# A change to a kernel

A Trainium2 kernel in Tile for eight cores. Each change is traced through the code before it is run; then its result is given, and at the end why.

## The inputs

From the reference program:

~~~python
D_MODEL = 1024
BATCH = 1
SEQ = 2048
DEPTH = 1
D_DN = 512
DN_HEADS = 4
DN_HEAD_DIM = 128
CONV_WIDTH = 4
CHUNK = 64
D_ATT = 512
ATT_HEADS = 8
ATT_HEAD_DIM = 64
DILATED_PATTERNS = ((128, 1), (512, 4), (2048, 16))
N_BUCKETS = 32
MAX_DISTANCE = 2048
D_MIX = D_DN + D_ATT
D_IN = 4 * D_DN + 2 * DN_HEADS + 4 * D_ATT
EPS = 1e-6
kernel_name = "hybrid_deltanet_dilated_attention_layer"
_drawn_inputs = setup_float32
def setup_float32(seed: int = 0) -> dict:
    key = jax.random.key(0)
    ks = jax.random.split(key, 11)
    x = jax.random.normal(ks[0], (BATCH, SEQ, D_MODEL), jnp.float32)
    norm_w = 1.0 + 0.1 * jax.random.normal(ks[1], (DEPTH, D_MODEL), jnp.float32)
    w_in = jax.random.normal(ks[2], (DEPTH, D_MODEL, D_IN), jnp.float32) * (D_MODEL ** -0.5)
    conv_w = jax.random.normal(ks[3], (DEPTH, CONV_WIDTH, 3 * D_DN), jnp.float32) * (CONV_WIDTH ** -0.5)
    a_log = jnp.log(jax.random.uniform(ks[4], (DEPTH, DN_HEADS), jnp.float32, minval=1.0, maxval=16.0))
    dt = jnp.exp(jax.random.uniform(ks[5], (DEPTH, DN_HEADS), jnp.float32,
                                    minval=math.log(1e-3), maxval=math.log(1e-1)))
    dt_bias = dt + jnp.log(-jnp.expm1(-dt))
    dn_norm_w = 1.0 + 0.1 * jax.random.normal(ks[6], (DEPTH, DN_HEAD_DIM), jnp.float32)
    q_norm_w = 1.0 + 0.1 * jax.random.normal(ks[7], (DEPTH, ATT_HEAD_DIM), jnp.float32)
    k_norm_w = 1.0 + 0.1 * jax.random.normal(ks[8], (DEPTH, ATT_HEAD_DIM), jnp.float32)
    rel_bias = 0.5 * jax.random.normal(ks[9], (ATT_HEADS, N_BUCKETS), jnp.float32)
    w_out = jax.random.normal(ks[10], (DEPTH, D_MIX, D_MODEL), jnp.float32) * (D_MIX ** -0.5)
    return {"x": x, "norm_w": norm_w, "w_in": w_in, "conv_w": conv_w, "a_log": a_log,
            "dt_bias": dt_bias, "dn_norm_w": dn_norm_w, "q_norm_w": q_norm_w,
            "k_norm_w": k_norm_w, "rel_bias": rel_bias, "w_out": w_out}
def setup_float32(seed=0):
    import zlib
    import numpy as np
    out = dict(_drawn_inputs(seed))
    spreads = {}
    factors = {'q_norm_w': 8.0, 'k_norm_w': 8.0}
    for name, (base, spread) in spreads.items():
        noise = np.random.default_rng([zlib.crc32(name.encode()), seed]).standard_normal(out[name].shape)
        drawn = base * np.exp(spread * noise) if base else spread * noise
        out[name] = __import__('jax').numpy.asarray(drawn.astype(out[name].dtype))
    for name, factor in factors.items():
        out[name] = (out[name] * factor).astype(out[name].dtype)
    return out
def setup_inputs():
    return {k: jnp.asarray(v).astype(jnp.bfloat16) for k, v in setup_float32(0).items()}
~~~

## The kernel

This version passes the check below. Parts that the changes do not touch are left out, as marked.

~~~python
import math
import numpy as np
import ml_dtypes
from concourse import mybir
import concourse.bass as bass
from concourse.kernels.custom_comms.mesh import (
    tile_mesh_allgather_device,
    tile_mesh_alltoall_device,
)
from concourse.replica_groups import get_cc_xor_peer_info
BF = mybir.dt.bfloat16
F32 = mybir.dt.float32
A = mybir.AluOpType
AF = mybir.ActivationFunctionType
AX = mybir.AxisListType
ET = mybir.EngineType
G8 = [list(range(8))]
NEG = -1.0e30
DBG = False
def input_shard_spec():
    return {}
def _t5_bucket(dist):
    max_exact = 16
    d = np.maximum(dist, 1).astype(np.float64)
    large = max_exact + (np.log(d / max_exact) / math.log(2048 / max_exact) * 16).astype(np.int32)
    large = np.minimum(large, 31)
    return np.where(dist < max_exact, dist, large).astype(np.int32)
def _consts():
    i = np.arange(128)
    I, J = i[:, None], i[None, :]
    parts = {}
    parts["ident"] = (I == J) * 1.0
    parts["nident"] = (I == J) * -1.0
    parts["flip"] = (I + J == 127) * 1.0
# ... lines 35 to 82 left out
    odd = np.repeat((np.arange(8) % 2).astype(np.float32)[:, None], 128, 1)
    return big, offs, oh, flag, odd
def kernel(tc, ins, outs):
    nc = tc.nc
    V, S_, T_, P_ = nc.vector, nc.scalar, nc.tensor, nc.gpsimd
# ... lines 88 to 92 left out
    bias_d = nc.dram_tensor("bias_skew", [1, 6 * 384], BF)
# ... lines 94 to 96 left out
    qn_w, kn_w = ins["q_norm_w"][0], ins["k_norm_w"][0]
    from contextlib import ExitStack
    with ExitStack() as es:
        pool = es.enter_context(tc.sbuf_pool(name="main", bufs=1))
# ... lines 101 to 107 left out
        def pa(shape, dt=F32):
            return pp.tile(shape, dt, tag="a", bufs=4, name="pa")
        def pd(shape, dt=F32):
            return pp.tile(shape, dt, tag="d", bufs=4, name="pd")
        dbg_n = [0]
        def dbg(name, ap):
            if not DBG:
                return
            sh = list(ap.shape)
            d = nc.dram_tensor("dbg_" + name, sh, ap.dtype)
            nc.sync.dma_start(out=d[tuple(slice(None) for _ in sh)], in_=ap)
        pid = nc.sync.partition_id()
        pidv = nc.vector.partition_id()
        x_sb = s1.tile([128, 2, 1024], BF, name="x_sb")
        xr = pool.tile([128, 2, 1024], BF, name="xr")
        x_h = s1.tile([4, 1024], BF, name="x_h")
        flag = pool.tile([128, 1], F32, name="flag")
        V.memset(flag[:], 0.0)
        crow = s1.tile([128, 128], BF, name="crow")
        V.memset(crow[:], 0.0)
        relb = pool.tile([33, 1], BF, name="relb")
        V.memset(relb[:], 1.0)
        odd = pool.tile([128, 1], F32, name="odd")
        NW, DNW, QNW, KNW = 48, 56, 57, 58
        for t in range(2):
            nc.sync.dma_start(out=x_sb[:, t], in_=x_in[bass.ds(pid * 256 + 128 * t, 128), :])
        cb = pool.tile([128, big.shape[1]], BF, name="cb")
        S_.dma_start(out=cb[:, 0:128], in_=big_d[:, 0:128])
        S_.dma_start(out=crow[0:48, :], in_=conv_w.rearrange("t (c p) -> (t c) p", p=128))
        S_.dma_start(out=crow[NW:NW + 8, :], in_=norm_w.rearrange("(c p) -> c p", p=128))
        S_.dma_start(out=crow[DNW:DNW + 1, :], in_=dn_w.unsqueeze(0))
        S_.dma_start(out=cb[:, 128:], in_=big_d[:, 128:])
        nc.sync.dma_start(out=x_h[:], in_=x_in[bass.ds(((pid + 7) & 7) * 256 + 252, 4), :])
        nc.sync.dma_start(out=flag[0:4], in_=flag_d[bass.ds(pid, 1), :].rearrange("o c -> c o"))
        def C(k):
            o, n = offs[k]
            return cb[:, o:o + n]
        alog = pool.tile([128, 8], BF, name="alog")
        for j in range(2):
# ... lines 147 to 150 left out
        oh = s1b.tile([33, 6 * 384], BF, name="oh")
        wr = w_in.rearrange("(k p) c -> p k c", p=128)
        w_ba = s1.tile([128, 8, 8], BF, name="w_ba")
        W = {}
        for nm, c0 in (("q", 0), ("k", 512), ("v", 1024), ("z", 1536), ("ga", 3592), ("av", 3080), ("aq", 2056), ("ak", 2568)):
            W[nm] = (s1b if nm[0] in "agz" else s1).tile([128, 8, 512], BF, name="w_" + nm)
# ... lines 157 to 165 left out
        kc = pool.tile([128, 8], F32, name="kc")
# ... lines 167 to 170 left out
        EPS, ONE, ZERO = kc[:, 0:1], kc[:, 3:4], kc[:, 4:5]
        ss = pool.tile([128, 3], F32, name="ss")
        V.memset(ss[:], 1.0)
        hT = s1b.tile([128, 8, 260], BF, name="hT")
        cols = pool.tile([128, 64], F32, name="cols")
        dg = s1.tile([128, 48, 128], BF, name="dg")
        sendA = s1.tile([128, 8, 528], BF, name="sendA")
        recvA = pool.tile([128, 8, 528], BF, name="recvA")
        sendV = s1.tile([128, 8, 256], BF, name="sendV")
        recvV = pool.tile([128, 8, 256], BF, name="recvV")
        sendZ = s1b.tile([128, 8, 256], BF, name="sendZ")
        recvZ = pool.tile([128, 8, 256], BF, name="recvZ")
        sendB = s1b.tile([128, 8, 256], BF, name="sendB")
        recvB = pool.tile([128, 8, 256], BF, name="recvB")
        sendQ = s1b.tile([64, 8, 256], BF, name="sendQ")
        sendK = s1b.tile([64, 8, 256], BF, name="sendK")
        Qa = pool.tile([128, 2048], BF, name="Qa")
        Ka = pool.tile([128, 2048], BF, name="Ka")
        idn = C("ident")
        rhsF = [pool.tile([128, 8, 128], BF, name=f"rhsF{k}") for k in range(2)]
        for k in range(2):
            P_.tensor_copy(rhsF[k][0:64], C("gsel")[0:64].unsqueeze(2).to_broadcast([64, 8, 128]))
        LT = pool.tile([128, 3, 128], BF, name="LT")
# ... lines 194 to 196 left out
        pm12 = pool.tile([128, 2], F32, name="pm12")
        P_.tensor_copy(pm12[:], C("pm12"))
        with tc.manual_schedule(engines={ET.Activation}):
            S_.preload_act_table_set("natural_log_exp_and_others")
            j0 = s1.tile([128, 1024], BF, name="j0")
            for t in range(2):
                S_.activation(j0[:], x_sb[:, t], AF.Square, accum_out=ss[:, t:t + 1])
            j3 = s1.tile([4, 1024], BF, name="j3")
            V.tensor_tensor(j3[:], x_h[:], x_h[:], A.mult)
            V.reduce_sum(ss[0:4, 2:3], j3[:], axis=AX.X)
            rs = pool.tile([128, 3], F32, name="rs")
            S_.activation(rs[:], ss[:], AF.Ln, bias=EPS, scale=1.0 / 1024)
            S_.activation(rs[:], rs[:], AF.Exp, scale=-0.5)
            pc = pd([128, 128], BF)
            T_.transpose(pc[:], crow[:], idn)
            V.tensor_copy(cols[:], pc[:, 0:64])
            xs = s1.tile([128, 2, 1024], BF, name="xs")
            xhs = s1.tile([4, 1024], BF, name="xhs")
            with tc.high_priority():
# ... lines 216 to 219 left out
                for g in range(4):
                    ph = (pd if g % 2 else pa)([128, 2, 260], BF)
                    for j in range(2):
                        ct = slice((2 * g + j) * 128, (2 * g + j) * 128 + 128)
                        for t in range(2):
                            T_.transpose(ph[:, j, 4 + 128 * t:132 + 128 * t], xs[:, t, ct], idn)
                        T_.transpose(ph[:, j, 0:4], xhs[:, ct], idn[0:4, 0:4])
                    for j in range(2):
                        kt = 2 * g + j
                        sc = cols[:, NW + kt:NW + kt + 1]
                        if g % 2:
                            S_.activation(hT[:, kt], ph[:, j], AF.Copy, scale=sc)
                        else:
                            V.tensor_scalar(hT[:, kt], ph[:, j], sc, None, A.mult)
            ea = pool.tile([128, 4], F32, name="ea")
            S_.activation(ea[:], alog[:, 0:4], AF.Exp)
            for c in range(8):
                for tap in range(4):
                    i = 12 * tap + c
                    e = (0, 1, 2, 1)[tap]
                    if e == 0:
                        S_.activation(dg[:, i], idn, AF.Copy, scale=cols[:, i:i + 1])
                    else:
                        (V if e == 1 else P_).tensor_scalar(dg[:, i], idn, cols[:, i:i + 1], None, A.mult)
# ... lines 244 to 247 left out
            for t in range(2):
                for kt in range(8):
                    T_.matmul(pb[:, t], hT[:, kt, 4 + 128 * t:132 + 128 * t], w_ba[:, kt], start=kt == 0, stop=kt == 7)
            arg = pool.tile([128, 2, 8], F32, name="arg")
            V.tensor_scalar(arg[:, :, 0:4], pb[:, :, 0:4], -1.0, None, A.mult)
            V.tensor_tensor(arg[:, :, 4:8], pb[:, :, 4:8], alog[:, 4:8].unsqueeze(1).to_broadcast([128, 2, 4]), A.add)
            ab = pool.tile([128, 2, 8], F32, name="ab")
# ... lines 255 to 257 left out
            sp = pool.tile([128, 2, 8], F32, name="sp")
            V.scalar_tensor_tensor(sp[:], arg[:], 0.0, ab[:], A.max, A.add)
            gb = pool.tile([128, 4, 2, 4], F32, name="gb")
            V.tensor_scalar(gb[:, 0], sp[:, :, 0:4], -1.0, None, A.mult)
            V.scalar_tensor_tensor(gb[:, 1], sp[:, :, 4:8], -1.0, ea[:].unsqueeze(1).to_broadcast([128, 2, 4]), A.mult, A.mult)
            def proj(w, c, n0, out):
                for kt in range(8):
                    T_.matmul(out, w[:, kt, c * 128:c * 128 + 128], hT[:, kt, 1 + n0:260], start=kt == 0, stop=kt == 7)
            def conv_pair(w, pr, base):
                u = wk.tile([128, 2, 259], BF, name="u")
                for j in range(2):
                    pj = pa([128, 259])
                    proj(w, 2 * pr + j, 0, pj[:])
                    if j:
                        S_.activation(u[:, j], pj[:], AF.Copy)
                    else:
                        V.tensor_copy(u[:, j], pj[:])
                c = pd([128, 2, 256])
                for j in range(2):
                    for i in range(4):
                        T_.matmul(c[:, j], dg[:, 12 * i + base + 2 * pr + j], u[:, j, i:i + 256], start=i == 0, stop=i == 3)
                return c
            def dup(t, pr, off):
                d = t[:, 4 * pr:4 * pr + 4, off:off + 256].rearrange("p (j u) f -> p u j f", u=2)
                return d[:, 0], d[:, 1]
            pss = pd([128, 2, 2, 4])
            for a, nm in enumerate(("q", "k")):
                for pr in range(2):
# ... lines 286 to 289 left out
                    sq = wk.tile([128, 2, 256], BF, name="sq")
                    V.tensor_tensor(sq[:], d0, d0, A.mult)
                    for j in range(2):
                        for t in range(2):
                            T_.matmul(pss[:, a, t, 2 * pr + j:2 * pr + j + 1], sq[:, j, 128 * t:128 * t + 128], C("ones")[:, 0:1], start=True, stop=True)
            S_.preload_act_table_set("natural_log_exp_and_others")
            lnr = pool.tile([128, 2, 8], F32, name="lnr")
# ... lines 297 to 299 left out
            hl = pool.tile([128, 4, 2, 2, 4], BF, name="hl")
# ... lines 301 to 306 left out
            for pr in range(2):
                u = wk.tile([128, 2, 259], BF, name="u")
                c = wk.tile([128, 2, 256], F32, name="vc")
                for j in range(2):
                    pj = pa([128, 259])
                    proj(W["v"], 2 * pr + j, 0, pj[:])
                    S_.activation(u[:, j], pj[:], AF.Copy)
                    for i in range(4):
                        w = cols[:, 12 * i + 8 + 2 * pr + j:12 * i + 9 + 2 * pr + j]
# ... lines 316 to 328 left out
        pool = es2.enter_context(tc.sbuf_pool(name="s2", bufs=1, reuse_waits="tile"))
        ident, flip, tri, gt, ones = C("ident"), C("flip"), C("tri"), C("gt"), C("ones")
        def bc1(ap, n):
            return ap.unsqueeze(1).to_broadcast([128, n, ap.shape[-1]])
        def bc2(ap, n):
            return ap.unsqueeze(2).to_broadcast([128, ap.shape[1], n])
        def mm(*a, **k):
            T_.matmul(*a, **k)
        Yd = pool0.tile([128, 8, 128], BF, name="Yd")
        Ydr = pool0.tile([128, 8, 128], BF, name="Ydr")
        Ya = [pool0.tile([64, 8, 128], BF, name=f"Ya{x}") for x in range(2)]
        bias = pool0.tile([128, 6, 256], BF, name="bias")
        bT, bN = bias[:, 0:3], bias[:, 3:6]
        half = (pidv & 1) * 4
        st = {}
        clk = [0.0]
        later = []
        def defer(ns, fn):
            later.append((clk[0] + ns, fn))
        def tick(ns):
            clk[0] += ns
            while True:
                due = [e for e in later if e[0] <= clk[0]]
                if not due:
                    return
                later.remove(due[0])
                due[0][1]()
        def halves(t, pr, lo):
            v = t[lo:lo + 64, 4 * pr:4 * pr + 4, :].rearrange("p (j u) f -> p u j f", u=2)
            return v[:, 0], v[:, 1]
        def proj_g(w, c, out):
            for kt in range(8):
                mm(out, w[:, kt, c * 128:c * 128 + 128], hT[:, kt, 4:260], start=kt == 0, stop=kt == 7)
                if kt % 2:
                    yield 262
        def g_z():
            for t in range(2):
                pj = pa([128, 4, 128])
                for kt in range(8):
                    mm(pj[:], hT[:, kt, 4 + 128 * t:132 + 128 * t], W["z"][:, kt], start=kt == 0, stop=kt == 7)
                    yield 213
                d = sendZ[:, :, 128 * t:128 * t + 128].rearrange("p (h u) f -> p u h f", u=2)
                S_.activation(d[:, 0], pj[:], AF.Silu)
                P_.tensor_copy(d[:, 1], d[:, 0])
            tile_mesh_alltoall_device(tc, recvZ[:], sendZ[:], replica_groups=G8)
        def g_ga():
            for pr in range(2):
                pj = pa([128, 2, 256])
                for j in range(2):
                    yield from proj_g(W["ga"], 2 * pr + j, pj[:, j])
                for u, d in enumerate(halves(sendB, pr, 64)):
                    S_.activation(d, pj[64 * u:64 * u + 64], AF.Silu)
            S_.preload_act_table_set("natural_log_exp_and_others")
            S_.dma_start(out=W["aq"][:], in_=wr[:, :, 2056:2568])
            S_.dma_start(out=W["ak"][:], in_=wr[:, :, 2568:3080])
            st["nle"] = True
        def g_bias():
            brow = s1b.tile([1, 6 * 384], BF, name="brow")
            for k in range(0, 6 * 384, 512):
                w = min(512, 6 * 384 - k)
                pbk = pa([1, 512])
                mm(pbk[:, 0:w], relb[:], oh[:, k:k + w], start=True, stop=True)
                S_.activation(brow[:, k:k + w], pbk[:, 0:w], AF.Copy)
                yield 213
            nc.sync.dma_start(out=bias_d[:, :], in_=brow[:])
            nc.sync.dma_start(out=bias[:], in_=bass.AP(tensor=bias_d, offset=0, ap=[[1, 128], [384, 6], [1, 256]]))
        def g_qk(nm, sd, dst, col, a):
            def norm(pr, pj, sq):
                pn = pa([128, 2, 256])
                mm(pn[:], C("blk64"), sq[:], start=True, stop=True)
                ri = wkb.tile([128, 2, 256], F32, name="ri")
                S_.activation(ri[:], pn[:], AF.Ln, bias=EPS, scale=1.0 / 64)
                S_.activation(ri[:], ri[:], AF.Exp, scale=-0.5, bias=kc[:, 2:3] if a == 0 else ZERO)
                def scale():
                    for u, d in enumerate(halves(sd, pr, 0)):
                        p = slice(64 * u, 64 * u + 64)
                        V.scalar_tensor_tensor(d, pj[p], cols[p, col:col + 1], ri[p], A.mult, A.mult)
                    if pr:
                        tile_mesh_alltoall_device(tc, dst[0:64].rearrange("p (r f) -> p r f", r=8), sd[:], replica_groups=G8)
                defer(1500, scale)
            for pr in range(2):
                pj = pa([128, 2, 256])
                for j in range(2):
                    yield from proj_g(W[nm], 2 * pr + j, pj[:, j])
                sq = wkb.tile([128, 2, 256], BF, name="sq")
                S_.activation(sq[:], pj[:], AF.Square)
                defer(900, lambda pr=pr, pj=pj, sq=sq: norm(pr, pj, sq))
        def g_av(pr):
            pj = pa([128, 2, 256])
            for j in range(2):
                yield from proj_g(W["av"], 2 * pr + j, pj[:, j])
            def evac():
                for u, d in enumerate(halves(sendB, pr, 0)):
                    if u and pr:
                        V.tensor_copy(d, pj[64 * u:64 * u + 64])
                    else:
                        S_.activation(d, pj[64 * u:64 * u + 64], AF.Copy)
            if pr == 0:
                defer(1, evac)
                return
            for _ in range(3):
                tick(1e6)
            evac()
            tile_mesh_alltoall_device(tc, recvB[:], sendB[:], replica_groups=G8)
            esb.close()
        def tl(name, shape, dt=BF):
            return pool.tile(shape, dt, name=name)
        big3 = [128, 8, 128]
        alt = [0]
        def pq(shape, dt=F32):
            alt[0] ^= 1
            return (pd if alt[0] and "dn" in st else pa)(shape, dt)
        def dn():
            gl = pool.tile([128, 8, 8], BF, name="gl")
            V.tensor_copy(gl[:].rearrange("p v (r t) -> p v r t", t=2),
                          recvA[:, bass.ds(half, 4), 512:528].rearrange("p r (t v) -> p v r t", v=8))
            qk = pool.tile([128, 4, 512], BF, name="qk")
            V.tensor_copy(qk[:], recvA[:, bass.ds(half, 4), 0:512])
            def qTn(n):
                return qk[:, n // 2, (n % 2) * 128:(n % 2) * 128 + 128]
            def kTn(n):
                return qk[:, n // 2, 256 + (n % 2) * 128:256 + (n % 2) * 128 + 128]
            LBH, LBL, GH, GL_, LQH, LQL, LKH, LKL = range(8)
            grep = pool.tile([128, 8, 16, 8], BF, name="grep")
# ... lines 453 to 456 left out
            idpm = cb[:, 0:256].rearrange("p (a b) -> p a b", a=2)
            T_.matmul(pG[:], gr[GH], bc1(tri, 3), start=True, stop=False)
            T_.matmul(pG[:], gr[GL_], bc1(tri, 3), start=False, stop=False)
            T_.matmul(pG[:, 0:2], gr[LKH], idpm, start=False, stop=False)
            T_.matmul(pG[:, 0:2], gr[LKL], idpm, start=False, stop=False)
            T_.matmul(pG[:, 0], gr[LBH], ident, start=False, stop=False)
            T_.matmul(pG[:, 0], gr[LBL], ident, start=False, stop=False)
            T_.matmul(pG[:, 2], gr[LQH], ident, start=False, stop=False)
            T_.matmul(pG[:, 2], gr[LQL], ident, start=False, stop=True)
            pg = pd([128, 4, 8])
            for k, terms in enumerate((
                    ((tri, GH), (tri, GL_), (ident, LBH), (ident, LBL), (ident, LKH), (ident, LKL)),
                    ((gt, GH), (gt, GL_), (ident, LKH), (ident, LKL)),
                    ((ones, GH), (ones, GL_)),
                    ((ident, LBH), (ident, LBL)))):
                for i, (m, v) in enumerate(terms):
                    T_.matmul(pg[:, k], m, gl[:, v], start=i == 0, stop=i == len(terms) - 1)
            h1 = pool.tile([128, 3, 128], BF, name="h1")
            V.tensor_copy(h1[:], pG[:])
            G2 = pool.tile([128, 3, 128], F32, name="G2")
            V.scalar_tensor_tensor(G2[:], h1[:], pm12[:, 0:1], pG[:], A.mult, A.add)
            h2 = pool.tile([128, 3, 128], BF, name="h2")
            V.tensor_copy(h2[:], G2[:])
            V.scalar_tensor_tensor(LT[0:64, 0:2], h2[0:64, 0:2], pm12[0:64, 1:2], G2[0:64, 0:2], A.mult, A.add)
            gp = pool.tile([128, 2, 128], BF, name="gp")
# ... lines 482 to 485 left out
            yield 3800
            st.update(kTn=kTn, qTn=qTn, qk=qk)
            while "nle" not in st:
                yield 1000
            eg = tl("eg", [128, 4, 8], F32)
# ... lines 491 to 493 left out
            V.tensor_scalar(nbeg[:], beg, -1.0, None, A.mult)
            st.update(beg=nbeg, tail=tail, beta=beta)
            D_n, An, Ad = tl("D_n", big3), tl("An", big3), tl("Ad", big3)
            HS = [slice(0, 4), slice(4, 8)]
            pes = []
            for h, sl in enumerate(HS):
                pk = pa([128, 4, 128])
                for n in range(4):
                    mm(pk[:, n], kTn(4 * h + n), kTn(4 * h + n), start=True, stop=True)
                pes.append(pk)
            for sl in HS:
                pe = pd([128, 4, 128])
                mm(pe[:], ident, bc1(C("mnat"), 4), start=True, stop=False)
                mm(pe[:], LT[:, 0], rhsF[0][:, sl], start=False, stop=True)
                S_.activation(D_n[:, sl], pe[:], AF.Exp)
# ... lines 509 to 515 left out
            for it in range(15):
                for h, sl in enumerate(HS):
# ... lines 518 to 521 left out
                    yield 262
            while "dn2" not in st:
                yield 500
            attT, qd, Bm, ktl = (st[k] for k in ("attT", "qd", "Bm", "ktl"))
            U = tl("U", big3)
            for sl in HS:
# ... lines 528 to 533 left out
            for b in (16, 32, 64):
                Uos = []
                for h, sl in enumerate(HS):
# ... lines 537 to 543 left out
                    for n in range(4):
                        T_.transpose(px[:, n], U[:, 4 * h + n], ident)
                    S_.activation(Tx[:, sl], px[:], AF.Copy)
                    yield 262
                for h, sl in enumerate(HS):
# ... lines 549 to 553 left out
            X, MT, RT = tl("X", [128, 8, 256]), tl("MT", big3), tl("RT", big3)
            for n in range(0, 8, 2):
                px = pd([128, 2, 256])
                for j in range(2):
                    mm(px[:, j], U[:, n + j], Bm[:, n + j], start=True, stop=True)
                S_.activation(X[:, n:n + 2], px[:], AF.Copy)
                yield 262
            for h, sl in enumerate(HS):
                pm_ = pd([128, 4, 128])
                for n in range(4):
                    mm(pm_[:, n], X[:, 4 * h + n, 128:256], ktl[:, 4 * h + n], start=True, stop=True)
                S_.activation(MT[:, sl], pm_[:], AF.Copy)
                yield 262
            S32, Sb = tl("S32", [128, 9, 128], F32), tl("Sb", [128, 9, 128])
            def chain(steps, zero):
                for n in range(steps):
                    pst = pd([128, 128])
                    z = zero and n == 0
                    mm(pst[:], ktl[:, n], X[:, n, 0:128], start=True, stop=z)
                    if z:
# ... lines 574 to 577 left out
                    mm(pst[:], MT[:, n], Sb[:, n], start=False, stop=True)
                    if n + 1 < 8:
                        V.scalar_tensor_tensor(Sb[:, n + 1], S32[:, n], glast[:, n:n + 1], pst[:], A.mult, A.add)
                    if n + 1 < steps or zero:
                        V.scalar_tensor_tensor(S32[:, n + 1], S32[:, n], glast[:, n:n + 1], pst[:], A.mult, A.add)
                    yield 480
            yield from chain(8, True)
            sta = tl("sta", [128, 8, 128], F32)
            tile_mesh_allgather_device(tc, sta[:], S32[:, 8], "R p f -> S p R f", replica_groups=G8)
            for h, sl in enumerate(HS):
                pr_ = pd([128, 4, 128])
                mm(pr_[:], ident, qd[:, sl], start=True, stop=False)
                for n in range(4):
                    mm(pr_[:, n], X[:, 4 * h + n, 128:256], attT[:, 4 * h + n], start=False, stop=n == 3)
                S_.activation(RT[:, sl], pr_[:], AF.Copy)
            zs = tl("zs", [128, 4, 256])
            V.tensor_copy(zs[:], recvZ[:, bass.ds(half, 4), :])
            yield 3500
            prev = sta[:, bass.ds((pidv + 7) & 7, 1), :].rearrange("p o f -> p (o f)")
            V.tensor_scalar(Sb[:, 0], prev, odd[:], None, A.mult)
            V.tensor_scalar(S32[:, 0], prev, odd[:], None, A.mult)
            yield 400
            yield from chain(7, False)
            oz, osq, oss = tl("oz", big3), tl("osq", big3, F32), tl("oss", [128, 8], F32)
            for h, sl in enumerate(HS):
                po = pd([128, 4, 128])
                for j in range(4):
                    n = 4 * h + j
                    mm(po[:, j], attT[:, n], X[:, n, 0:128], start=True, stop=False)
                    mm(po[:, j], RT[:, n], Sb[:, n], start=False, stop=True)
                S_.activation(osq[:, sl], po[:], AF.Square)
                V.tensor_tensor(oz[:, sl], po[:], zs[:, 2 * h:2 * h + 2].rearrange("p r (t f) -> p (r t) f", t=2), A.mult)
                V.reduce_sum(oss[:, sl], osq[:, sl], axis=AX.X)
                yield 300
            ors = tl("ors", [128, 8], F32)
            S_.activation(ors[:], oss[:], AF.Ln, bias=EPS, scale=1.0 / 128)
            S_.activation(ors[:], ors[:], AF.Exp, scale=-0.5)
            yield 1200
            yp = tl("yp", big3)
            V.tensor_tensor(yp[:], oz[:], bc2(ors[:], 128), A.mult)
            yield 1000
            pyt = pd(big3, BF)
            for n in range(8):
                T_.transpose(pyt[:, n], yp[:, n], ident)
            S_.activation(Yd[:], pyt[:], AF.Copy, scale=cols[:, DNW:DNW + 1])
            tile_mesh_alltoall_device(tc, Ydr[:], Yd[:], replica_groups=G8)
            es2.close()
            st["dn"] = True
        def dn2():
            while "beg" not in st:
                yield 1e9
            kTn, qTn, qk, nbeg, tail, beta = (st[k] for k in ("kTn", "qTn", "qk", "beg", "tail", "beta"))
            attT, qd, D_t, egr = tl("attT", big3), tl("qd", big3), tl("D_t", big3), tl("egr", big3)
            vs = tl("vs", [128, 4, 256])
            V.tensor_copy(vs[:], recvV[:, bass.ds(half, 4), :])
            Bm, ktl, kn = tl("Bm", [128, 8, 256]), tl("ktl", big3), tl("kn", big3)
            for h in range(2):
                sl = slice(4 * h, 4 * h + 4)
                pe = pa([128, 4, 128])
                mm(pe[:], ident, bc1(C("mtr"), 4), start=True, stop=False)
                mm(pe[:], LT[:, 1], rhsF[1][:, sl], start=False, stop=True)
                S_.activation(D_t[:, sl], pe[:], AF.Exp, scale=-1.0)
                yield 430
                pq = pa([128, 4, 128])
                for n in range(4):
                    mm(pq[:, n], kTn(4 * h + n), qTn(4 * h + n), start=True, stop=True)
                defer(500, lambda pq=pq, sl=sl: V.tensor_tensor(attT[:, sl], pq[:], D_t[:, sl], A.mult))
                yield 260
                pe = pa([128, 4, 128])
                mm(pe[:], LT[:, 2], rhsF[1][:, sl], start=True, stop=True)
                S_.activation(egr[:, sl], pe[:], AF.Exp)
                defer(700, lambda h=h, sl=sl: V.tensor_tensor(
                    qd[:, sl].rearrange("p (r t) c -> p r t c", t=2),
                    qk[:, 2 * h:2 * h + 2, 0:256].rearrange("p r (t c) -> p r t c", t=2),
                    egr[:, sl].rearrange("p (r t) c -> p r t c", t=2), A.mult))
                yield 213
            pkn = pa(big3, BF)
            for n in range(8):
                T_.transpose(pkn[:, n], kTn(n), ident)
            S_.activation(kn[:], pkn[:], AF.Copy)
            yield 530
            def scales():
                for n in range(8):
                    V.tensor_scalar(ktl[:, n], kn[:, n], tail[:, n:n + 1], None, A.mult)
                    V.tensor_scalar(Bm[:, n, 128:256], kn[:, n], nbeg[:, n:n + 1], None, A.mult)
                    yield 150
            pvn = pa(big3, BF)
            for n in range(8):
                T_.transpose(pvn[:, n], vs[:, n // 2, (n % 2) * 128:(n % 2) * 128 + 128], ident)
            yield 530
            ks = scales()
            for n in range(8):
                S_.activation(Bm[:, n, 0:128], pvn[:, n], AF.Copy, scale=beta[:, n:n + 1])
                next(ks)
                yield 200
            tick(3000)
            st.update(attT=attT, qd=qd, Bm=Bm, ktl=ktl, dn2=True)
        def tok(ap, p, n):
            if p == 0:
                return ap[:, n * 128:n * 128 + 128]
            if p == 1:
                return ap[:, (n % 4) * 512 + n // 4:(n % 4) * 512 + n // 4 + 509:4]
            return ap[:, n:n + 2033:16]
        def tok2(ap, p, n):
            if p == 0:
                return ap[:, n * 128 - 128:n * 128 + 128]
            o = (n % 4) * 512 + n // 4 - 512
            return ap[:, o:o + 1021:4]
        def g_att():
            s3 = es.enter_context(tc.sbuf_pool(name="s3", bufs=1, side="right", reuse_waits="tile"))
            wk = es.enter_context(tc.sbuf_pool(name="wk3", bufs=2, side="right", reuse_waits="tile"))
            w_o = s3.tile([128, 8, 1024], BF, name="w_o")
            nc.sync.dma_start(out=xr[:, 0], in_=x_in[bass.ds(pid * 128, 128), :])
            nc.sync.dma_start(out=xr[:, 1], in_=x_in[bass.ds(pid * 128 + 1024, 128), :])
            nc.sync.dma_start(out=w_o[:], in_=w_out.rearrange("(t p) c -> p t c", p=128))
            va = []
            for p in range(3):
                v = s3.tile([128, 16, 128], BF, name=f"va{p}")
                P_.memset(v[:, :, 64:128], 1.0)
                va.append(v)
            mx = [s3.tile([128, 16], F32, name=f"mx{p}") for p in range(3)]
            for p in range(2):
                for g in range(8):
                    yield 475
                    pmx = pa([128, 2, 256])
                    T_.matmul(pmx[:], flip, bc1(bN[:, p], 2), start=True, stop=False)
                    first = []
                    for j in range(2):
                        n = 2 * g + j
                        if n % (16 if p == 0 else 4) == 0:
                            T_.matmul(pmx[:, j, 128:256], tok(Qa, p, n), tok(Ka, p, n), start=False, stop=j == 1)
                            first.append(j)
                        else:
                            T_.matmul(pmx[:, j], tok(Qa, p, n), tok2(Ka, p, n), start=False, stop=j == 1)
                    if first:
                        V.reduce_max(mx[p][:, 2 * g:2 * g + 1], pmx[:, 0:1, 128:256], axis=AX.X)
                        V.reduce_max(mx[p][:, 2 * g + 1:2 * g + 2], pmx[:, 1:2], axis=AX.X)
                    else:
                        V.reduce_max(mx[p][:, 2 * g:2 * g + 2], pmx[:], axis=AX.X)
            for g in range(4):
                yield 475
                pmx = pa([128, 4, 128])
                T_.matmul(pmx[:], flip, bc1(bN[:, 2, 128:256], 4), start=True, stop=False)
                for j in range(4):
                    T_.matmul(pmx[:, j], tok(Qa, 2, 4 * g + j), tok(Ka, 2, 4 * g + j), start=False, stop=j == 3)
                V.reduce_max(mx[2][:, 4 * g:4 * g + 4], pmx[:], axis=AX.X)
            rh3 = s3.tile([128, 16, 16], BF, name="rh3")
            V.tensor_tensor(rh3[:], bc2(mx[2][:], 16), bc1(C("m3"), 16), A.mult)
            rh2 = s3.tile([128, 4, 4, 4], BF, name="rh2")
            V.tensor_tensor(rh2[:], mx[1][:].rearrange("p (r b) -> p r b", r=4).unsqueeze(3).to_broadcast([128, 4, 4, 4]),
                            C("m2").unsqueeze(1).unsqueeze(1).to_broadcast([128, 4, 4, 4]), A.mult)
            mj = s3.tile([128, 16], F32, name="mj")
            mb = s3.tile([128, 16], BF, name="mb")
            def joint():
                pj = pa([128, 2, 16])
                for r in range(16):
                    mm(pj[:, 0], C("sel3")[:, 15 - r:143 - r], rh3[:, r], start=r == 0, stop=r == 15)
                for r in range(4):
                    mm(pj[:, 1], C("sel2")[:, 3 - r:131 - r], rh2[:, r].rearrange("p b c -> p (b c)"), start=r == 0, stop=r == 3)
                V.tensor_tensor(mj[:], mx[0][:], pj[:, 0], A.max)
                V.tensor_tensor(mb[:], mj[:], pj[:, 1], A.max)
                def rows():
                    for b in range(4):
                        pmt = pa([1, 4, 128])
                        for n in range(4):
                            mm(pmt[:, n], mb[:, 4 * b + n:4 * b + n + 1], ident, start=True, stop=True)
                        S_.activation(Qa[64:65, 512 * b:512 * b + 512], pmt[:].rearrange("p a t -> p (a t)"), AF.Copy, scale=-1.0)
                defer(1000, rows)
            defer(1000, joint)
            rB = recvB[:].rearrange("p r f -> p (r f)")
            for p in range(3):
                for h in range(2):
                    pv = pa([128, 8, 128], BF)
                    for n in range(8):
                        T_.transpose(pv[:, n], tok(rB, p, 8 * h + n), ident)
                    yield 530
                    S_.activation(va[p][:, 8 * h:8 * h + 8, 0:64], pv[:, :, 0:64], AF.Copy)
            def to_rank0(parts):
                groups = [(i, g) for i in range(len(parts)) for g in (range(1, 4), range(4, 8))]
                with tc.collective(replica_groups=G8, shared_outs=[p[2][:] for p in parts], sems=len(groups), alternate_barrier_sems=True) as cc:
                    for arm in tc.SwitchCoreId([ET.Pool, ET.SP]):
                        rank = arm.logical % 8
                        if rank:
                            peer = get_cc_xor_peer_info(arm.logical, rank, node_id_4=arm.node_id_4)
                            for k, (i, g) in enumerate(groups):
                                if rank in g:
                                    cc.remote_dma(parts[i][2][:, rank], parts[i][3][:], remote_sem=cc.sems[k], pid=peer.peer_pid,
                                                  routing_id=peer.peer_routing_id, dma_engine_mask=peer.peer_dma_mask)
                            continue
                        cc.wait_entry_barrier(synchronizes=[])
                        for k, (i, g) in enumerate(groups):
                            x, c, oa, ow = parts[i]
                            dst = outs[0][0, 1024 * x:1024 * x + 1024, 512 * c:512 * c + 512].rearrange("(r p) d -> p r d", p=128)
                            total = sum(
                                bin(get_cc_xor_peer_info(arm.logical + r, r, node_id_4=arm.node_id_4).peer_dma_mask).count("1")
                                for r in g)
                            if g[0] == 1:
                                nc.sync.dma_start(out=dst[:, 0], in_=ow[:])
                            cc.wait_inc(cc.sems[k], total, acquire=[oa[:, g[0]:g[-1] + 1]])
                            nc.sync.dma_start(out=dst[:, g[0]:g[-1] + 1], in_=oa[:, g[0]:g[-1] + 1])
            def op_y(x):
                if "s4" not in st:
                    st["s4"] = es.enter_context(tc.sbuf_pool(name="s4", bufs=1, reuse_waits="tile"))
                Yc = st["s4"].tile([128, 4, 128], BF, name=f"Yc{x}")
                for u in range(2):
                    V.tensor_copy(Yc[64 * u:64 * u + 64], Yrs[x][:].rearrange("p (t u) f -> p u t f", u=2)[:, u])
                return Yc
            def op_dn(x, c):
                pf = pq([128, 512])
                for t in range(4):
                    T_.matmul(pf[:], Ydr[:, 2 * t + x], w_o[:, t, 512 * c:512 * c + 512], start=t == 0, stop=False)
                return pf
            def op_at(x, c, pf, Yc):
                oa = st["s4"].tile([128, 8, 512], BF, name=f"oa{x}{c}")
                ow = st["s4"].tile([128, 512], BF, name=f"ow{x}{c}")
                for t in range(4):
                    T_.matmul(pf[:], Yc[:, t], w_o[:, 4 + t, 512 * c:512 * c + 512], start=False, stop=t == 3)
                V.tensor_tensor(ow[:], pf[:], xr[:, x, 512 * c:512 * c + 512], A.add)
                return (x, c, oa, ow)
            def op_first():
                st["Yc0"] = op_y(0)
                to_rank0([op_at(0, 0, op_dn(0, 0), st["Yc0"])])
            Yrs = []
            pend = []
            def flush(depth=1):
                while len(pend) > depth:
                    pend.pop(0)()
            for b in range(4):
                pO = (pd if "dn" in st else pa)([128, 512])
                first = [True]
                def pv_mm(out, lhsT, rhs, last=False, pO=pO, first=first):
                    mm(out, lhsT, rhs, start=first[0], stop=last, skip_group_check=True)
                    first[0] = False
                for p in range(2):
                    for jj in range(2):
                        pS = pq([128, 2, 2, 128])
                        mm(pS[:].rearrange("p a c q -> p a (c q)"), flip, bc1(bT[:, p], 2), start=True, stop=False)
                        info = []
                        for j in range(2):
                            n = 4 * b + 2 * jj + j if p == 0 else 4 * (2 * jj + j) + b
                            prev = (n > 0) if p == 0 else (b > 0)
                            info.append((n, prev))
                            for c in ((0, 1) if prev else (0,)):
                                mm(pS[:, j, c], tok(Ka, p, n - c), tok(Qa, p, n), start=False, stop=j == 1 and c == int(prev))
                        pT = wk.tile([128, 2, 2, 128], BF, name="pT", bufs=4)
                        if all(pv for _, pv in info):
                            S_.activation(pT[:], pS[:], AF.Exp)
                        else:
                            S_.activation(pT[:, :, 0], pS[:, :, 0], AF.Exp)
                            if info[1][1]:
                                S_.activation(pT[:, 1, 1], pS[:, 1, 1], AF.Exp)
                        yield 480
                        flush()
                        def pv(info=info, p=p, jj=jj, pT=pT, pO=pO, pv_mm=pv_mm):
                            for j in range(2):
                                n, prev = info[j]
                                q = 2 * jj + j
                                o = pO[:, 128 * q:128 * q + 128] if p == 0 else pO[:, q:512:4]
                                for c in ((0, 1) if prev else (0,)):
                                    pv_mm(o, va[p][:, n - c], pT[:, j, c])
                        pend.append(pv)
                        yield 260
                pS = pq([128, 16, 32])
                mm(pS[:], flip, bT[:, 2, 32 * b:32 * b + 32].unsqueeze(1).to_broadcast([128, 16, 32]), start=True, stop=False)
                for r in range(16):
                    mm(pS[:, r], tok(Ka, 2, r), Qa[:, 512 * b + r:512 * b + r + 497:16], start=False, stop=r == 15)
                pT3 = wk.tile([128, 16, 32], BF, name="pT3")
                S_.activation(pT3[:], pS[:], AF.Exp)
                yield 700
                flush()
                def fin(b=b, pT3=pT3, pO=pO, pv_mm=pv_mm):
                    for r in range(16):
                        pv_mm(pO[:, r:512:16], va[2][:, r], pT3[:, r], last=r == 15)
                    li = wk.tile([128, 512], F32, name="li")
                    lg = wk.tile([64, 512], F32, name="lg")
                    S_.activation(li[64:128], pO[64:128], AF.Ln)
                    V.tensor_tensor(lg[:], pO[0:64], recvB[64:128, 2 * b:2 * b + 2].rearrange("p a c -> p (a c)"), A.mult)
                    S_.activation(li[64:128], li[64:128], AF.Exp, scale=-1.0)
                    V.tensor_tensor(Ya[b // 2][:, 4 * (b % 2):4 * (b % 2) + 4].rearrange("p a c -> p (a c)"), lg[:], li[64:128], A.mult)
                    if b % 2:
                        Yr = wk.tile([64, 8, 128], BF, name="Yr")
                        tile_mesh_alltoall_device(tc, Yr[:], Ya[b // 2][:], replica_groups=G8)
                        Yrs.append(Yr)
                pend.append(fin)
                yield 400
                if b == 2 and "dn" in st:
                    op_first()
                    yield 1700
            flush(0)
            while "dn" not in st:
                yield 10000
            if "Yc0" not in st:
                op_first()
            last = [op_at(0, 1, op_dn(0, 1), st["Yc0"])]
            pfs = [op_dn(1, c) for c in range(2)]
            Yc = op_y(1)
            last += [op_at(1, c, pfs[c], Yc) for c in range(2)]
            to_rank0(last)
        with tc.manual_schedule(engines={ET.Activation, ET.PE, ET.DVE, ET.Pool}):
            rest = [g_ga, lambda: g_av(0), dn2, g_bias, lambda: g_qk("aq", sendQ, Qa, QNW, 0), lambda: g_qk("ak", sendK, Ka, KNW, 1), lambda: g_av(1), g_att]
            cur = [None]
            def fill(ns):
                while ns > 0:
                    if cur[0] is None:
                        if not rest:
                            return False
                        cur[0] = rest.pop(0)()
                    try:
                        v = next(cur[0])
                        ns -= v
                        tick(min(v, 3000))
                    except StopIteration:
                        cur[0] = None
                return True
            for _ in g_z():
                pass
            for t in dn():
                fill(t)
            while fill(100000):
                pass
~~~

## The check

Each version is built for the chip and then run in the instruction-level simulator with its race detector on. The run must end, and the outputs must be finite and agree with the reference within bounds. A version can fail by a data race, a semaphore race, a deadlock, NaN or inf, wrong values, a read of memory that it has not written, or a refusal by the build. The simulator fills memory that was never written with NaN and refuses most reads of bytes that still belong to an earlier tile. Tile gives a tile its slot at its first write; tiles of one tag take their slots in the order in which the code first writes them, while other ready work may be reordered; a deadlock over slots is found when the kernel is built.

## Change 1, to the kernel above

~~~diff
--- before.py
+++ after.py
@@ -695,10 +695,24 @@
                 v = s3.tile([128, 16, 128], BF, name=f"va{p}")
                 P_.memset(v[:, :, 64:128], 1.0)
                 va.append(v)
+            rB = recvB[:].rearrange("p r f -> p (r f)")
+            todo = [(p, h) for p in range(3) for h in range(2)]
+            def va_fill(n):
+                for _ in range(n):
+                    if not todo:
+                        return
+                    p, h = todo.pop(0)
+                    pv = pa([128, 8, 128], BF)
+                    for k in range(8):
+                        T_.transpose(pv[:, k], tok(rB, p, 8 * h + k), ident)
+                    yield 530
+                    S_.activation(va[p][:, 8 * h:8 * h + 8, 0:64], pv[:, :, 0:64], AF.Copy)
             mx = [s3.tile([128, 16], F32, name=f"mx{p}") for p in range(3)]
             for p in range(2):
                 for g in range(8):
                     yield 475
+                    if p and g % 2 == 0:
+                        yield from va_fill(1)
                     pmx = pa([128, 2, 256])
                     T_.matmul(pmx[:], flip, bc1(bN[:, p], 2), start=True, stop=False)
                     first = []
@@ -742,16 +756,12 @@
                         for n in range(4):
                             mm(pmt[:, n], mb[:, 4 * b + n:4 * b + n + 1], ident, start=True, stop=True)
                         S_.activation(Qa[64:65, 512 * b:512 * b + 512], pmt[:].rearrange("p a t -> p (a t)"), AF.Copy, scale=-1.0)
+                    st["rows"] = True
                 defer(1000, rows)
             defer(1000, joint)
-            rB = recvB[:].rearrange("p r f -> p (r f)")
-            for p in range(3):
-                for h in range(2):
-                    pv = pa([128, 8, 128], BF)
-                    for n in range(8):
-                        T_.transpose(pv[:, n], tok(rB, p, 8 * h + n), ident)
-                    yield 530
-                    S_.activation(va[p][:, 8 * h:8 * h + 8, 0:64], pv[:, :, 0:64], AF.Copy)
+            yield from va_fill(100)
+            while "rows" not in st:
+                yield 500
             def to_rank0(parts):
                 groups = [(i, g) for i in range(len(parts)) for g in (range(1, 4), range(4, 8))]
                 with tc.collective(replica_groups=G8, shared_outs=[p[2][:] for p in parts], sems=len(groups), alternate_barrier_sems=True) as cc:
~~~

### Trace

1. The diff, hunk by hunk.
 - Hunk 1a: `rB`, `todo` (six `(p, h)` pairs) and the generator `va_fill(n)` are defined before the `mx` loop. They touch recvB, `va[p]`, tag "a" (4 bufs, `[128, 8, 128]` BF) on PE and ACT.
 - Hunk 1b: `if p and g % 2 == 0: yield from va_fill(1)` sits after `yield 475` and before `pmx = pa(...)`.
 - Hunk 2: `st["rows"] = True` is added. The old va loop is replaced by `yield from va_fill(100)` and by `while "rows" not in st: yield 500`.

2. Are all six va blocks still written, and before use? `todo` is (0,0),(0,1),(1,0),(1,1),(2,0),(2,1). With p=0 the call never happens. With p=1, g=0,2,4,6 give four calls, which pop (0,0) to (1,1). `va_fill(100)` then pops (2,0) and (2,1), and its third trip returns at `if not todo`. Each pop writes `va[p][:, 8*h:8*h+8, 0:64]`, so columns 0:64 of all 16 blocks in three tiles are filled. Columns 64:128 come from `P_.memset(v[:, :, 64:128], 1.0)`, above all of this. The first reader is `pv_mm(o, va[p][:, n - c], ...)` in the b loop, after both. Coverage equals that of the removed block.

3. Do the Python names resolve? `p`, `h`, `k`, `pv` and the parameter `n` are local to `va_fill`, so the outer `p` and `g` of the `mx` loop are not disturbed. `va`, `rB`, `todo` and `tok` are bound before the first call. The later `def pv(...)` lives in another scope. `rB` had no reader other than the moved loop. Nothing is unbound.

4. Who writes recvB before the earlier transposes read it? `g_av(1)` ends with `evac()` and `tile_mesh_alltoall_device(tc, recvB[:], sendB[:], ...)`, and `rest` places it before g_att. sendB rows 0:64 come from the two evacs: pr=0 deferred by 1 ns and forced by ticks, pr=1 called directly. Rows 64:128 come from g_ga. The first transpose is now traced after 8+ yields of g_att rather than after 20, but still behind the collective, so the tracked read-after-write makes PE wait for arrival. Could that wait form a cycle? PE would be waiting on every core's sendB, whose ACT and DVE writers are ahead in those in-order streams, and on a send traced earlier. Nothing later on PE feeds it. The earlier position can cost stall time only.

5. PSUM tag "a". `[128, 8, 128]` BF is 2048 bytes per partition, one bank, as before. At p=1, g=0: the pv transposes are written, `yield 530`, the ACT copy reads pv, then pmx is allocated, two matmuls close the group, and DVE reads it in the same segment. Thus g_att holds at most one live pv when it hands control back. What else may take an "a" slot during that yield? `joint` and `rows` are not deferred until after the p=2 part, so in trips g=0..6 they cannot. On the last two blocks `joint` can run in a yield: pv live plus one pj, read at once by `V.tensor_tensor`. That makes two live of four. `rows` allocates four pmt tiles, each read by ACT before the next is requested, and it now runs when no pv is open. The dn branch may interleave; its printed late allocations (px, pm_, pst, pr_, po, pyt) use pd. Its lines 518 to 553 are partly left out. No slot's reader waits behind a fifth request in the printed code.

6. Does a transpose break an open accumulation group? The Trainium skill's PSUM page says that a transpose of 2-byte elements clears its bank's written bits. pv owns its own bank, because two live tiles never share one. The call is placed before pmx's `start=True` matmul rather than between it and the `stop` matmuls. The b=0..3 pO groups start much later. The element layout has unit step and runs of 128, so every pair is an aligned word.

7. Can `while "rows" not in st` spin for ever? The new line has 20 spaces, the level of `for b` in rows, so it executes once rows has emitted all four Qa writes. Take the defer of joint at clock T. The two remaining blocks yield 530 each, so tick reaches T+1060 and runs joint, which defers rows to T+2060. The loop then yields 500: T+1560, not due; T+2060, and `e[0] <= clk[0]` holds with exact integers in floats, so rows runs. The next resume leaves the loop. `fill` ticks after every yield whoever calls it, including the final `while fill(100000)`, so progress does not depend on dn finishing.

8. Is Qa row 64 still ordered? Formerly six yields of 530 gave 3180 ns, covering joint at 1060 and rows at 2120, before the b loop. With only two yields left the write could have slipped past the first pS, but the added loop closes that: the four `S_.activation(Qa[64:65, ...])` are traced before any `tok(Qa, p, n)` of the b loop. The pmx matmuls that need the old row 64 are all traced before joint. Write-after-read against those is tracked on the tile.

9. Interleaving shift. g_att's yields before b=0 grow by 2 × 500 ns, so dn advances about 1000 ns more by then. Does the possible change of `"dn" in st` matter? `pO` fixes its pool at the start of each b. `op_first` runs at b == 2 or after the loop, and at b == 2 fin(1) has been flushed, so `Yrs[0]` exists. s4 opens only inside op_y, which needs dn and hence follows `es2.close()`. All cores trace one program, so collective order agrees.

10. SBUF and neighbours. No new tile exists, and va's first write is still the Pool memset, so placement is unchanged. On ACT the copies reading PSUM and writing bf16 SBUF are legal and identical to the removed ones. DVE receives no new instruction. No semaphore code changed by hand.

11. Weighing. The riskiest access is the first b-loop read of Qa row 64 now that four yields left its neighbourhood; `while "rows" not in st` closes it. Next is the earlier recvB read, closed by the collective traced in g_av(1). The residue is the partly left-out dn body and its slot use under shifted timing. The forecast is that the version passes.

Verdict before the run: it passes the check (chance of passing: 88 in 100).

### Result

The version passed the check.

## Why change 1 passed

A near version produced NaN or inf:

~~~text
concourse.bass_interp.WorkerFailure: Worker process crashed during simulation: 1 (exit code 1), 2 (exit code 1), 3 (exit code 1), 4 (exit code 1), 5 (exit code 1), 6 (exit code 1), 7 (exit code 1), 8 (exit code 1)
Worker 1 raised bass_rust.NonfiniteError: dt.float32@pa_1575_set:[[512, 128], [256, 2], [1, 128]]_acted has 1359 nonfinite elements, 4.1473388671875%
(The other workers' errors are in this exception's `raised`, and on stderr.)
~~~

From that version to this one:

~~~diff
--- before.py
+++ after.py
@@ -712,5 +712,5 @@
                 for g in range(8):
                     yield 475
-                    if 8 * p + g >= 6 and g % 2 == 0:
+                    if p and g % 2 == 0:
                         yield from va_fill(1)
                     pmx = pa([128, 2, 256])
@@ -757,8 +757,10 @@
                             mm(pmt[:, n], mb[:, 4 * b + n:4 * b + n + 1], ident, start=True, stop=True)
                         S_.activation(Qa[64:65, 512 * b:512 * b + 512], pmt[:].rearrange("p a t -> p (a t)"), AF.Copy, scale=-1.0)
+                    st["rows"] = True
                 defer(1000, rows)
             defer(1000, joint)
-            for _ in va_fill(100):
-                yield _
+            yield from va_fill(100)
+            while "rows" not in st:
+                yield 500
             def to_rank0(parts):
                 groups = [(i, g) for i in range(len(parts)) for g in (range(1, 4), range(4, 8))]
~~~

The rule comes from the code: `rows` writes the negated row maxima into `Qa[64:65, ...]`, and Tile orders that write against the score matmuls by where it is traced. If the matmuls are traced first, they read the older row 64, and `AF.Exp` gets scores without that shift. The left-out lines set up row 64 of Ka and its initial content in Qa.

Here four blocks go at p=1 and two are left. With T the clock at `defer(1000, joint)`, the yields give T+530 and T+1060. At T+1060 `joint` runs and defers `rows` to T+2060. `while "rows" not in st: yield 500` advances to T+1560 and T+2060, so `rows` is traced before the first `pS`.

In the near version `8 * p + g >= 6` started at p=0, g=6. That spent five blocks, left one yield and had no loop. `joint` then ran at T+1010, inside the b loop, and `rows` at T+2010. Both p=0 `pS` of b=0 were already traced.

The message's pattern, `[256, 2], [1, 128]` with `_acted`, fits `S_.activation(pT[:, :, 0], pS[:, :, 0], AF.Exp)`: 1359 of 128·2·128 = 32768 is 4.147%. By trace order the likely tile is b=0, p=0, jj=0, overflowing in Exp.

On a chip. No chip run of this version is shown, and a pass in the simulator leaves that open.

The trace in hindsight. The forecast was right. Steps 7 and 8 decided it: step 8 saw that two remaining yields of 530 no longer cover `joint` and `rows`, and step 7 counted the added loop to T+2060. Steps 5 and 11 left a doubt over tag "a" slots beside the partly left-out dn body; the build and the pass settle that for this trace order. Step 8 took the content of row 64 before `rows` as given, though its initialisation is in left-out lines.

To carry over. When work is moved out of a stretch whose yields drive a deferred write, recount the clock to that write's due time, and check that something forces the write to be traced before its first reader.
